# A change to a kernel

A Trainium2 kernel in Tile for eight cores. Each change is traced through the code before it is run; then its result is given, and at the end why.

## The inputs

From the reference program:

~~~python
D_MODEL = 1024
BATCH = 1
SEQ = 256
DEPTH = 2
CHUNK = 64
Q_BLOCK = 128
HEAD_DIM = 64
N_HEADS_DIFF = 4
N_HEADS_SB = 4
N_HEADS_FOX = 4
DIFF_VDIM = 2 * HEAD_DIM
WIDTH_DIFF = N_HEADS_DIFF * DIFF_VDIM
WIDTH_SB = N_HEADS_SB * HEAD_DIM
WIDTH_FOX = N_HEADS_FOX * HEAD_DIM
N_BRANCH = 3
ROPE_THETA = 10000.0
N_EXPERTS = 8
TOP_K = 2
D_FF = 3584
ALPHA = (2 * DEPTH) ** 0.25
BETA = (8 * DEPTH) ** -0.25
N_DENSE = (DEPTH + 1) // 2
N_MOE = DEPTH // 2
SPLIT_SIZES = (
    N_HEADS_DIFF * 2 * HEAD_DIM,
    N_HEADS_DIFF * 2 * HEAD_DIM,
    WIDTH_DIFF,
    WIDTH_SB, WIDTH_SB, WIDTH_SB,
    WIDTH_FOX, WIDTH_FOX, WIDTH_FOX,
    N_HEADS_FOX,
    N_BRANCH * D_MODEL,
)
N_IN = sum(SPLIT_SIZES)
kernel_name = "hybrid_diff_stickbreak_fox_moe_deepnorm"
~~~

The reference program's inputs, by name, type and shape, before any split over the cores:

~~~text
x: bfloat16 [1, 256, 1024]
ln_in_g: bfloat16 [1024]
ln_in_b: bfloat16 [1024]
w_in: bfloat16 [2, 1024, 6148]
b_forget: bfloat16 [2, 4]
lam_q1: bfloat16 [2, 64]
lam_k1: bfloat16 [2, 64]
lam_q2: bfloat16 [2, 64]
lam_k2: bfloat16 [2, 64]
diff_norm_g: bfloat16 [2, 128]
w_up_diff: bfloat16 [2, 512, 1024]
w_up_sb: bfloat16 [2, 256, 1024]
w_up_fox: bfloat16 [2, 256, 1024]
w_out: bfloat16 [2, 1024, 1024]
ln_mix_g: bfloat16 [2, 1024]
ln_mix_b: bfloat16 [2, 1024]
ln_ffn_g: bfloat16 [2, 1024]
ln_ffn_b: bfloat16 [2, 1024]
w_gate_dense: bfloat16 [1, 1024, 3584]
w_up_dense: bfloat16 [1, 1024, 3584]
w_down_dense: bfloat16 [1, 3584, 1024]
w_router: bfloat16 [1, 1024, 8]
b_router: bfloat16 [1, 8]
w_gate_moe: bfloat16 [1, 8, 1024, 3584]
w_up_moe: bfloat16 [1, 8, 1024, 3584]
w_down_moe: bfloat16 [1, 8, 3584, 1024]
~~~

## The kernel

This version passes the check below.

~~~python
import math
import numpy as np
import concourse.bass as bass
from concourse import mybir
S = 256
D = 1024
DFF = 3584
FFC = DFF // 8
NIN = 6148
ALPHA = 4.0 ** 0.25
AF = mybir.ActivationFunctionType
AL = mybir.AluOpType
AX = mybir.AxisListType
GROUPS = [list(range(8))]
ALL = ("core_a", "core_b", "hbm")
def input_shard_spec():
    return {
        "w_up_diff": (None, None, ALL),
        "w_up_sb": (None, None, ALL),
        "w_up_fox": (None, None, ALL),
        "w_out": (None, ALL, None),
        "w_gate_dense": (None, None, ALL),
        "w_up_dense": (None, None, ALL),
        "w_down_dense": (None, ALL, None),
        "w_gate_moe": (None, ALL, None, None),
        "w_up_moe": (None, ALL, None, None),
        "w_down_moe": (None, ALL, None, None),
    }
def _tables():
    import ml_dtypes
    inv = 10000.0 ** (-np.arange(32, dtype=np.float32) / 32)
    ang = np.arange(S, dtype=np.float32)[:, None] * inv[None, :]
    p = np.arange(128)
    cos = np.cos(ang)[:, p % 32].T
    sin = np.sin(ang)[:, p % 32].T * np.where(p % 64 < 32, -1.0, 1.0)[:, None]
    cf = np.zeros((2, 128, 644), np.float32)
    cf[0, :, 0:256] = cos
    cf[0, :, 256:512] = sin[p ^ 32]
    cf[1, :, 0:256] = 1.0
    cf[0, :, 512:640] = 1.0
    cf[1, :, 576:640] = 1.0
    cf[0, :, 640:644] = [1.0, 0.0, -0.5, 0.0]
    cf[1, :, 640:644] = [0.0, 1.0, 0.0, 0.0]
    neg = -1e30
    cb = np.zeros((2, 128, 384), np.float32)
    k = np.arange(128)
    cb[0, :, 0:128] = np.where(k[None] // 64 <= k[:, None] // 64, 0, neg)
    cb[1, :, 0:128] = np.where(k[None] <= k[:, None], 0, neg)
    cb[:, :, 128:256] = np.where(k[:, None] < k[None], 0, neg)
    cb[:, p, 256 + (p ^ 32)] = 1.0
    eye = np.eye(128, dtype=np.float32)
    j = np.arange(128)
    cg = np.zeros((128, 384), np.float32)
    cg[:, 0:128] = -(j[:, None] >= j[None, :]).astype(np.float32)
    cg[:, 128:256] = -(j[:, None] <= j[None, :]).astype(np.float32)
    cg[:, 256:384] = -1.0
    es = np.zeros((8, 128, 8), np.float32)
    for c in range(8):
        es[c, :, c] = 1.0
    tb = np.zeros((128, 512), np.float32)
    tb[:, 0:128] = (j[:, None] < j[None, :]).astype(np.float32)
    tb[:, 128:256] = 1.0
    tb[:, 256:512] = np.arange(256)[None]
    lsel = np.zeros((2, 256), np.float32)
    lsel[0, 0:128] = 1.0
    lsel[1, 128:256] = 1.0
    b = ml_dtypes.bfloat16
    return cf, cb.astype(b), cg, es, tb.astype(b), lsel, eye.astype(b)
def kernel(tc, ins, outs):
    nc = tc.nc
    bf = mybir.dt.bfloat16
    f32 = mybir.dt.float32
    pid = nc.sync.partition_id()
    sf = nc.sync.snap(pid // 4)
    head = nc.sync.snap(pid % 4)
    h64 = nc.sync.snap(head * 64)
    hd64 = nc.sync.snap(head * 64 * (1 - sf))
    cf_np, cb_np, cg_np, es_np, tb_np, lsel_np, eye_np = _tables()
    d_cf = nc.inline_tensor(cf_np, name="tab_cf")
    d_id = nc.inline_tensor(eye_np, name="tab_id")
    d_cb = nc.inline_tensor(cb_np, name="tab_cb")
    d_cg = nc.inline_tensor(cg_np, name="tab_cg")
    d_es = nc.inline_tensor(es_np, name="tab_es")
    d_tb = nc.inline_tensor(tb_np, name="tab_tb")
    d_ls = nc.inline_tensor(lsel_np, name="tab_ls")
    from contextlib import ExitStack
    with ExitStack() as st:
        big = st.enter_context(tc.sbuf_pool(name="big", bufs=1))
        act = st.enter_context(tc.sbuf_pool(name="act", bufs=1))
        pp = st.enter_context(tc.psum_pool(name="pp", bufs=7))
        pw_ = st.enter_context(tc.psum_pool(name="pwarm", bufs=1))
        stm = ExitStack()
        mix = stm.enter_context(tc.sbuf_pool(name="mix", bufs=1))
        con = wrk = mix
        def bank(dt=f32, n=512):
            return pp.tile([128, n], dt, tag="bank", name="bank")
        def ld(out, in_, after=None, eng=None):
            d = (eng or nc.sync).dma_start(out=out, in_=in_)
            if after is not None:
                tc.add_manual_dep(d.ins, after.ins.name, mybir.DependencyInfo(mybir.DependencyClass.Sync, mybir.DependencyReason.DATA), reason="pace")
            return d
        sched = st.enter_context(tc.manual_schedule(engines={mybir.EngineType.SP}))
        nc.scalar.preload_act_table_set("natural_log_exp_and_others")
        xa = con.tile([128, 2, D], bf, tag="mt", name="xa")
        xsrc = ins["x"][0].rearrange("(t p) f -> t p f", p=128)
        ld(out=xa[:, 0, :], in_=xsrc[0])
        ld(out=xa[:, 1, :], in_=xsrc[1], eng=nc.scalar)
        idt = act.tile([128, 128], bf, name="idt")
        ld(out=idt[:], in_=d_id[:, :])
        ident = idt[:]
        xt = con.tile([32, D], bf, tag="sg", name="xt")
        wtile = act.tile([128, 512], bf, name="wtile")
        nc.vector.memset(wtile[:], 0.5)
        wbank = pw_.tile([128, 512], f32, name="wbank")
        onest = act.tile([128, 128], bf, name="onest")
        nc.vector.memset(onest[:], 1.0 / 1024)
        onesm = onest[:]
        def warm(n, cols=512):
            for _ in range(n):
                tc.keep_in_program_order(nc.tensor.matmul(wbank[:, 0:cols], onesm, wtile[:, 0:cols], start=True, stop=True))
        warm(8)
        prow = con.tile([82, 128], bf, name="prow")
        prow0 = con.tile([16, 128], bf, name="prow0")
        ld(out=prow0[0:8, :], in_=ins["ln_in_g"][:].rearrange("(c f) -> c f", f=128), eng=nc.scalar)
        ld(out=prow0[8:16, :], in_=ins["ln_in_b"][:].rearrange("(c f) -> c f", f=128), eng=nc.scalar)
        WQ = 385
        KB = 1024
        OFF_DN = 90 * KB
        lamt = con.tile([2, 4, 64], bf, name="lamt")
        lsel = con.tile([2, 256], f32, name="lsel")
        small = [(lamt[:, i, :], ins[nm][:, :]) for i, nm in enumerate(("lam_q1", "lam_k1", "lam_q2", "lam_k2"))]
        small.append((lsel[:], d_ls[:, :]))
        for i, nm in enumerate(("ln_mix_g", "ln_mix_b", "ln_ffn_g", "ln_ffn_b")):
            small.append((prow[16 * i : 16 * i + 16, :], ins[nm][:, :].rearrange("l (c f) -> (l c) f", f=128)))
        small.append((prow[64:66, :], ins["diff_norm_g"][:, :]))
        def load_qkv(l, after=None):
            w = mix.tile([128, 8, WQ], bf, tag="wqkv", name=f"wqkv{l}")
            wi = ins["w_in"][l]
            for i, (bd, bs) in enumerate(((0, 1536), (64, 2304), (512, 1792), (576, 2560), (1024, 2048), (1088, 2816))):
                off = h64 + hd64 + sf * (bs - bd) + bd
                ld(out=w[:, :, 64 * i : 64 * i + 64], in_=wi[:, bass.ds(off, 64)].rearrange("(k p) f -> p k f", p=128), after=after)
                for _ in range(min(2, len(small))):
                    ld(*small.pop(0))
            ld(out=w[:, :, 384:385], in_=wi[:, bass.ds(head + 3072, 1)].rearrange("(k p) f -> p k f", p=128), after=after)
            return w
        def load_gates(l, after=None):
            w = mix.tile([128, 8, 384], bf, tag="wgt", name=f"wgt{l}")
            for b in range(3):
                ld(out=w[:, :, b * 128 : b * 128 + 128],
                   in_=ins["w_in"][l][:, bass.ds(pid * 128 + (3076 + b * 1024), 128)].rearrange("(k p) f -> p k f", p=128), after=after)
            return w
        wsf = con.tile([128, 2, 4, 128], bf, name="wsf")
        nc.gpsimd.memset(wsf[64:128, 0], 0.0)
        nc.gpsimd.memset(wsf[0:64, 1], 0.0)
        def load_mix(l, after=None):
            wu = con.tile([128, 4, 128], bf, tag="wu", name=f"wu{l}")
            ld(out=wu[:], in_=ins["w_up_diff"][l].rearrange("(h p) f -> p h f", p=128), after=after)
            ld(out=wsf[0:64, 0], in_=ins["w_up_sb"][l].rearrange("(h p) f -> p h f", p=64), after=after)
            ld(out=wsf[64:128, 1], in_=ins["w_up_fox"][l].rearrange("(h p) f -> p h f", p=64), after=after)
            wo = con.tile([128, D], bf, tag="wo", name=f"wo{l}")
            ld(out=wo[:], in_=ins["w_out"][l], after=after)
            return wu, wo
        wq = [load_qkv(0), None]
        ld(out=xt[:], in_=ins["x"][0, bass.ds(pid * 32, 32), :])
        cf = con.tile([128, 644], f32, name="cf")
        ld(out=cf[:], in_=d_cf[bass.ds(sf, 1), :, :].rearrange("o p f -> p (o f)"))
        cb = con.tile([128, 384], bf, name="cb")
        ld(out=cb[:], in_=d_cb[bass.ds(sf, 1), :, :].rearrange("o p f -> p (o f)"))
        cg = con.tile([128, 384], f32, name="cg")
        ld(out=cg[:], in_=d_cg[:, :])
        sel, nsel, srms = cf[:, 640:641], cf[:, 641:642], cf[:, 642:643]
        vat = [con.tile([128, 2, 128], bf, name=f"vat{l}") for l in range(2)]
        for l in range(2):
            nc.gpsimd.memset(vat[l][:], 0.0)
        bfg = con.tile([1, 2], bf, name="bfg")
        ld(out=bfg[:], in_=ins["b_forget"][:, bass.ds(head, 1)].rearrange("l o -> o l"))
        wg = [load_gates(0), None]
        wmix = [load_mix(0), None]
        wdgu = big.tile([128, 8, 2 * FFC], bf, offset=OFF_DN, name="wdgu")
        wdd = big.tile([128, 4, D], bf, offset=OFF_DN + 14 * KB, name="wdd")
        tb = act.tile([128, 512], bf, name="tb")
        ld(out=tb[:], in_=d_tb[:, :])
        esel = act.tile([128, 8], f32, name="esel")
        ld(out=esel[:], in_=d_es[bass.ds(pid, 1), :, :].rearrange("o p f -> p (o f)"))
        wr = act.tile([128, 8, 8], bf, name="wr")
        ld(out=wdgu[:, :, 0:448], in_=ins["w_gate_dense"][0].rearrange("(k p) f -> p k f", p=128))
        ld(out=wdgu[:, :, 512:896], in_=ins["w_up_dense"][0][:, 0:384].rearrange("(k p) f -> p k f", p=128))
        ld(out=wdgu[:, :, 448:512], in_=ins["w_up_dense"][0][:, 384:448].rearrange("(k p) f -> p k f", p=128))
        ld(out=wr[:], in_=ins["w_router"][0].rearrange("(k p) f -> p k f", p=128))
        brt = act.tile([1, 8], bf, name="brt")
        ld(out=brt[:], in_=ins["b_router"][:, :])
        ones1 = act.tile([1, 128], bf, name="ones1")
        nc.vector.memset(ones1[:], 1.0)
        onesv = con.tile([128, 128], bf, name="onesv")
        nc.vector.memset(onesv[:], 1.0 / 128)
        eps5 = act.tile([128, 1], f32, name="eps5")
        nc.vector.memset(eps5[:], 1e-5)
        eps6 = con.tile([128, 1], f32, name="eps6")
        nc.vector.memset(eps6[:], 1e-6)
        prm0 = act.tile([128, 16], f32, name="prm0")
        pt0 = bank(bf, 1024)
        nc.tensor.transpose(pt0[:, 0:16], prow0[:], ident[0:16, 0:16])
        nc.vector.tensor_copy(prm0[:], pt0[:, 0:16])
        st6 = con.tile([128, 2, 2, 6], f32, name="st6")
        mv = con.tile([128, 2, 2], f32, name="mv")
        lnx = con.tile([128, 2], f32, name="lnx")
        rsx = con.tile([128, 2], f32, name="rsx")
        xn = con.tile([128, 2, D], bf, tag="th", name="xn")
        def new_hT():
            return [act.tile([128, 4, S], bf, tag=f"hT{i}", name=f"hT{i}") for i in range(2)]
        def feat(tiles):
            return lambda c: tiles[c // 4][:, c % 4, :]
        hT = feat(new_hT())
        for t in range(2):
            for j in range(2):
                nc.vector.bn_stats(st6[:, t, j, :], xa[:, t, j * 512 : j * 512 + 512])
            nc.vector.bn_aggr(mv[:, t, :], st6[:, t, :, :])
            nc.scalar.activation(lnx[:, t : t + 1], mv[:, t, 1:2], AF.Ln, bias=eps5[:])
            nc.scalar.activation(rsx[:, t : t + 1], lnx[:, t : t + 1], AF.Exp, scale=-0.5)
            nc.vector.tensor_scalar(out=xn[:, t, :], in0=xa[:, t, :], scalar1=mv[:, t, 0:1], scalar2=rsx[:, t : t + 1], op0=AL.subtract, op1=AL.mult)
        for i in range(4):
            b = bank(bf, 1024)
            for j in range(2):
                c = 2 * i + j
                for t in range(2):
                    nc.tensor.transpose(b[:, j * 256 + t * 128 : j * 256 + t * 128 + 128], xn[:, t, c * 128 : c * 128 + 128], ident)
            for j in range(2):
                c = 2 * i + j
                if i % 2 == 0:
                    nc.vector.tensor_scalar(out=hT(c), in0=b[:, j * 256 : j * 256 + 256], scalar1=prm0[:, c : c + 1], scalar2=prm0[:, 8 + c : 9 + c], op0=AL.mult, op1=AL.add)
                else:
                    nc.scalar.activation(hT(c), b[:, j * 256 : j * 256 + 256], AF.Identity, scale=prm0[:, c : c + 1], bias=prm0[:, 8 + c : 9 + c])
        prm = act.tile([128, 82], f32, name="prm")
        def col8(i):
            return prm[:, i * 8 : i * 8 + 8].unsqueeze(2).to_broadcast([128, 8, 32])
        WA, WB, WC = 2, 2, 10
        def exchange(pairs, **kw):
            with tc.collective(replica_groups=GROUPS, shared_outs=[o[:] for o, _ in pairs], sems=len(pairs)) as cc:
                incs = [cc.remote_dma_broadcast_einops(o[:], src, remote_sem=sem, **kw) for (o, src), sem in zip(pairs, cc.sems)]
                for (o, _), sem, inc in zip(pairs, cc.sems, incs):
                    cc.wait_inc(sem, inc, acquire=[o[:]])
        def pl_act(name):
            return tc.keep_in_program_order(nc.scalar.preload_act_table_set(name))
        def layernorm(zp, gi, bi, outs_, filler=None):
            zb = act.tile([128, 2, 8, 32], bf, name="zb")
            nc.scalar.copy(zb[:, 0, 0:4, :].rearrange("p c t -> p (c t)"), zp[0])
            nc.scalar.activation(zb[:, 1, 0:4, :].rearrange("p c t -> p (c t)"), zp[0], AF.Square)
            nc.vector.tensor_copy(zb[:, 0, 4:8, :].rearrange("p c t -> p (c t)"), zp[1])
            nc.vector.tensor_tensor(out=zb[:, 1, 4:8, :], in0=zb[:, 0, 4:8, :], in1=zb[:, 0, 4:8, :], op=AL.mult)
            ps = bank()
            for c in range(8):
                m = nc.tensor.matmul(ps[:, 0:64].rearrange("p (a t) -> p a t", a=2), onesm, zb[:, :, c, :], start=c == 0, stop=c == 7)
                if c == 0:
                    tc.keep_in_program_order(m)
            if filler:
                filler()
            mom = act.tile([128, 2, 32], f32, name="mom")
            nc.vector.tensor_copy(mom[:].rearrange("p a t -> p (a t)"), ps[:, 0:64])
            mean = mom[:, 0, :]
            m2 = act.tile([128, 32], f32, name="m2")
            nc.vector.tensor_tensor(out=m2[:], in0=mean, in1=mean, op=AL.mult)
            t1 = act.tile([128, 8, 32], f32, name="t1")
            var = act.tile([128, 32], f32, name="var")
            nc.vector.tensor_tensor(out=var[:], in0=mom[:, 1, :], in1=m2[:], op=AL.subtract)
            for i in range(2):
                nc.vector.tensor_tensor(out=t1[:, 4 * i : 4 * i + 4, :], in0=zp[i].rearrange("p (c t) -> p c t", c=4), in1=mean.unsqueeze(1).to_broadcast([128, 4, 32]), op=AL.subtract)
            lnv = act.tile([128, 32], f32, name="lnv")
            nc.scalar.activation(lnv[:], var[:], AF.Ln, bias=eps5[:])
            rstd = act.tile([128, 32], f32, name="rstd")
            nc.scalar.activation(rstd[:], lnv[:], AF.Exp, scale=-0.5)
            t2 = act.tile([128, 8, 32], f32, name="t2")
            for i in range(2):
                cs = slice(4 * i, 4 * i + 4)
                nc.vector.tensor_tensor(out=t2[:, cs, :], in0=t1[:, cs, :], in1=col8(gi)[:, cs, :], op=AL.mult)
            t3 = act.tile([128, 8, 32], f32, tag="t1", name="t3")
            for i in range(2):
                cs = slice(4 * i, 4 * i + 4)
                nc.vector.tensor_tensor(out=t3[:, cs, :], in0=t2[:, cs, :], in1=rstd[:].unsqueeze(1).to_broadcast([128, 4, 32]), op=AL.mult)
            for i in range(2):
                cs = slice(4 * i, 4 * i + 4)
                a = nc.vector.tensor_tensor(out=outs_[i], in0=t3[:, cs, :], in1=col8(bi)[:, cs, :], op=AL.add)
            return a, t3
        def gather_h(zp, gi, bi, hook=None):
            hs = [act.tile([128, 4, 32], bf, tag=f"hs{i}", name=f"hs{i}") for i in range(2)]
            res = act.tile([128, 8, 32], f32, tag="res", name="res")
            a, t3 = layernorm(zp, gi, bi, [h[:] for h in hs], lambda: warm(WC))
            tiles = new_hT()
            exchange([(tiles[i], hs[i][:]) for i in range(2)], repeat="R p c t -> S p c (R t)")
            a = nc.vector.tensor_tensor(out=res[:], in0=t3[:], in1=col8(bi), op=AL.add)
            if hook:
                hook(a)
            return feat(tiles), res
        def residual_psum(res):
            zp = [bank(), bank()]
            for i in range(2):
                m = nc.tensor.matmul(zp[i][:, 0:128], aident[:], res[:, 4 * i : 4 * i + 4, :].rearrange("p c t -> p (c t)"), start=True, stop=False, skip_group_check=True)
                tc.keep_in_program_order(m)
            return [b[:, 0:128] for b in zp]
        def new_send():
            return [act.tile([128, 8, 4, 32], bf, tag=f"send{i}", name=f"send{i}") for i in range(2)]
        def send_copy(send, i, b, scale=1.0):
            o = send[i // 2][:, :, 2 * (i % 2) : 2 * (i % 2) + 2, :].rearrange("p s c t -> p c s t")
            src = b[:].rearrange("p (c s t) -> p c s t", c=2, s=8)
            if i % 2 == 0:
                return nc.vector.tensor_scalar(out=o, in0=src, scalar1=scale, scalar2=None, op0=AL.mult)
            return nc.scalar.activation(o, src, AF.Copy, scale=scale)
        def reduce_partials(send, a, res, hook=None):
            recv = [act.tile([128, 8, 4, 32], bf, tag=f"recv{i}", name=f"recv{i}") for i in range(2)]
            a = pl_act("natural_log_exp_and_others")
            if hook:
                hook(a)
            zp = residual_psum(res)
            warm(WA)
            exchange([(recv[i], send[i][:]) for i in range(2)], rearrange="R p S c t -> S p R c t")
            for i in range(2):
                for r in range(8):
                    nc.tensor.matmul(zp[i], ident, recv[i][:, r, :, :].rearrange("p c t -> p (c t)"), start=False, stop=r == 7, skip_group_check=True)
            warm(WB)
            return zp
        aident = act.tile([128, 128], f32, name="aident")
        nlam = con.tile([128, 2], f32, name="nlam")
        gdn = con.tile([128, 2], f32, name="gdn")
        def parameters():
            pt = bank(bf, 1024)
            nc.tensor.transpose(pt[:, 0:66], prow[0:66, :], ident[0:66, 0:66])
            nc.vector.tensor_copy(prm[:, 16:82], pt[:, 0:66])
            nc.vector.tensor_copy(prm[:, 0:16], prm0[:])
            lp = con.tile([2, 2, 64], f32, name="lp")
            nc.vector.tensor_tensor(out=lp[:], in0=lamt[:, 0::2, :], in1=lamt[:, 1::2, :], op=AL.mult)
            ls2 = con.tile([2, 2], f32, name="ls2")
            nc.vector.tensor_reduce(ls2[:], lp[:], axis=AX.X, op=AL.add)
            le2 = con.tile([2, 2], f32, name="le2")
            nc.scalar.activation(le2[:], ls2[:], AF.Exp)
            ldif = con.tile([2, 1], f32, name="ldif")
            nc.vector.tensor_tensor(out=ldif[:], in0=le2[:, 1:2], in1=le2[:, 0:1], op=AL.subtract)
            plam = bank()
            for l in range(2):
                li = 0.8 - 0.6 * math.exp(-0.3 * l)
                nc.tensor.matmul(plam[:, l : l + 1], lsel[:, l * 128 : l * 128 + 128], ldif[:], start=True, stop=True)
                nc.vector.tensor_scalar(out=nlam[:, l : l + 1], in0=plam[:, l : l + 1], scalar1=-li, scalar2=sel, op0=AL.add, op1=AL.mult)
                nc.vector.tensor_scalar(out=nlam[:, l : l + 1], in0=nlam[:, l : l + 1], scalar1=nsel, scalar2=None, op0=AL.add)
                nc.vector.tensor_scalar(out=gdn[:, l : l + 1], in0=prm[:, 80 + l : 81 + l], scalar1=1.0 - li, scalar2=sel, op0=AL.mult, op1=AL.mult)
                nc.vector.tensor_scalar(out=gdn[:, l : l + 1], in0=gdn[:, l : l + 1], scalar1=nsel, scalar2=None, op0=AL.add)
        res0 = act.tile([128, 8, 32], f32, tag="res", name="res")
        def input_residual():
            px = bank(bf, 1024)
            for c in range(8):
                nc.tensor.transpose(px[:, c * 32 : c * 32 + 32], xt[:, c * 128 : c * 128 + 128], ident[0:32, 0:32])
            nc.vector.tensor_scalar(out=aident[:], in0=ident, scalar1=ALPHA, scalar2=None, op0=AL.mult)
            layernorm([px[:, 0:128], px[:, 128:256]], 0, 1, [res0[:, 0:4, :], res0[:, 4:8, :]])
        def mixer(l, hT, res, h_up=None, h_red=None, h_mid=None):
            w = wq[l]
            def proj(ps, lo, hi, lhs, rhs, start_bank):
                a = None
                for c in range(8):
                    m = nc.tensor.matmul(ps[:, lo:hi], lhs(c), rhs(c), start=(c == 0 and start_bank), stop=c == 7, skip_group_check=True)
                    a = a or m
                return a
            hc = lambda c: hT(c)
            pq, pk = bank(), bank()
            for hf in range(2):
                for b, lo in ((pq, 0), (pk, 128)):
                    for c in range(4 * hf, 4 * hf + 4):
                        nc.tensor.matmul(b[:, 0:256], w[:, c, lo : lo + 128], hT(c), start=c == 0, stop=c == 7)
            pv = bank()
            def values(t):
                proj(pv, t * 256, t * 256 + 129, lambda c: hT(c)[:, t * 128 : t * 128 + 128], lambda c: w[:, c, 256:385], t == 0)
                nc.tensor.matmul(pv[:, t * 256 + 128 : t * 256 + 129], ones1[:], bfg[:, l : l + 1], start=False, stop=True, skip_group_check=True)
            qr = wrk.tile([128, 512], bf, name="qr")
            rope = []
            for i, src in enumerate((pq, pk)):
                qc = wrk.tile([128, 256], bf, name=f"qc{i}")
                qs = wrk.tile([128, 256], bf, name=f"qs{i}")
                nc.vector.tensor_tensor(out=qc[:], in0=src[:, 0:256], in1=cf[:, 0:256], op=AL.mult)
                nc.vector.tensor_tensor(out=qs[:], in0=src[:, 0:256], in1=cf[:, 256:512], op=AL.mult)
                rope.append((qc, qs))
            values(0)
            for i, (qc, qs) in enumerate(rope):
                b = bank()
                nc.tensor.matmul(b[:, 0:256], ident, qc[:], start=True, stop=False)
                nc.tensor.matmul(b[:, 0:256], cb[:, 256:384], qs[:], start=False, stop=True)
                if i == 0:
                    nc.scalar.activation(qr[:, 0:256], b[:, 0:256], AF.Copy, scale=0.125)
                else:
                    nc.vector.tensor_copy(qr[:, 256:512], b[:, 0:256])
            values(1)
            pg = [bank(), bank()]
            def gate(b):
                for c in range(8):
                    nc.tensor.matmul(pg[b // 2][:, (b % 2) * 256 : (b % 2) * 256 + 256], wg[l][:, c, b * 128 : b * 128 + 128], hT(c), start=c == 0, stop=c == 7)
            q, k = qr[:, 0:256], qr[:, 256:512]
            fp = pv[:].rearrange("p (t f) -> p t f", t=2)[:, :, 128]
            fa = wrk.tile([128, 2], f32, name="fa")
            nc.scalar.activation(fa[:], fp, AF.Abs)
            fe = wrk.tile([128, 2], f32, name="fe")
            nc.scalar.activation(fe[:], fa[:], AF.Exp, scale=-1.0)
            fl = wrk.tile([128, 2], f32, name="fl")
            nc.scalar.activation(fl[:], fe[:], AF.Ln, bias=1.0)
            lf = wrk.tile([128, 2], f32, name="lf")
            nc.vector.scalar_tensor_tensor(out=lf[:], in0=fp, scalar=0.0, in1=fl[:], op0=AL.min, op1=AL.subtract)
            lfb = wrk.tile([128, 2, 128], f32, name="lfb")
            nc.vector.tensor_scalar(out=lfb[:], in0=lf[:].unsqueeze(2).to_broadcast([128, 2, 128]), scalar1=nsel, scalar2=None, op0=AL.mult)
            vp = pv[:].rearrange("p (t f) -> p t f", t=2)
            v = wrk.tile([128, 2, 128], bf, name="v")
            nc.scalar.copy(v[:], vp[:, :, 0:128])
            va = vat[l]
            nc.gpsimd.tensor_scalar(out=va[:, :, 0:64], in0=v[:, :, 0:64], scalar1=nsel, scalar2=None, op0=AL.mult)
            v0 = wrk.tile([128, 2, 128], bf, name="v0")
            nc.gpsimd.tensor_scalar(out=v0[:], in0=v[:], scalar1=sel, scalar2=None, op0=AL.mult)
            v1 = wrk.tile([128, 2, 128], bf, name="v1")
            nc.gpsimd.tensor_tensor(out=v1[:], in0=v[:], in1=cf[:, 512:640].unsqueeze(1).to_broadcast([128, 2, 128]), op=AL.mult)
            mm = nc.tensor.matmul
            kw = dict(skip_group_check=True)
            psb = bank()
            mm(psb[:, 0:128], ident, cb[:, 128:256], start=True, stop=False, **kw)
            mm(psb[:, 256:384], ident, cb[:, 128:256], start=False, stop=False, **kw)
            mm(psb[:, 0:256], k[0:64, 0:128], q[0:64, :], start=False, stop=False, **kw)
            mm(psb[:, 256:384], k[0:64, 128:256], q[0:64, 128:256], start=False, stop=False, **kw)
            ss = []
            for m in range(2):
                b = bank()
                r = slice(64 * m, 64 * m + 64)
                mm(b[:, 0:128], ident, cb[:, 0:128], start=True, stop=False, **kw)
                mm(b[:, 256:384], ident, cb[:, 0:128], start=False, stop=False, **kw)
                mm(b[:, 0:128], q[r, 0:128], k[r, 0:128], start=False, stop=m == 0, **kw)
                mm(b[:, 128:384], q[r, 128:256], k[r, 0:256], start=False, stop=m == 0, **kw)
                if m == 1:
                    mm(b[:, 0:128], lfb[:, 0, :], cg[:, 128:256], start=False, stop=True, **kw)
                    mm(b[:, 128:384], lfb[:, 0, :], cg[:, 128:384], start=False, stop=False, **kw)
                    mm(b[:, 256:384], lfb[:, 1, :], cg[:, 128:256], start=False, stop=True, **kw)
                ss.append(b)
            if l == 1:
                gate(0)
            sa = wrk.tile([128, 384], f32, name="sa")
            nc.scalar.activation(sa[:], psb[:, 0:384], AF.Abs)
            se = wrk.tile([128, 384], f32, name="se")
            nc.scalar.activation(se[:], sa[:], AF.Exp, scale=-1.0)
            sl = wrk.tile([128, 384], f32, name="sl")
            nc.scalar.activation(sl[:], se[:], AF.Ln, bias=1.0)
            su = wrk.tile([128, 384], f32, name="su")
            nc.vector.scalar_tensor_tensor(out=su[:], in0=psb[:, 0:384], scalar=0.0, in1=sl[:], op0=AL.max, op1=AL.add)
            mm(psb[:, 0:384], cg[:, 0:128], su[:], start=False, stop=False, **kw)
            mm(psb[:, 128:256], cg[:, 256:384], su[:, 256:384], start=False, stop=True, **kw)
            if h_mid:
                parameters()
            gate(l)
            sat = wrk.tile([128, 384], bf, name="sat")
            nc.scalar.activation(sat[:], psb[:, 0:384], AF.Exp)
            nmx = wrk.tile([128, 2, 2], f32, name="nmx")
            ssum = wrk.tile([128, 2, 2], f32, name="ssum")
            rs = wrk.tile([128, 2, 2], f32, name="rs")
            pr = wrk.tile([128, 2, 384], bf, name="pr")
            dg = wrk.tile([128, 2, 2, 128], bf, name="dg")
            wT = wrk.tile([128, 2, 384], bf, name="wT")
            po = bank()
            for m in range(2):
                for qi, (lo, hi) in enumerate(((0, 128), (128, 384))):
                    nc.vector.tensor_reduce(nmx[:, m, qi : qi + 1], ss[m][:, lo:hi], axis=AX.X, op=AL.max, negate=True)
                    nc.scalar.activation(pr[:, m, lo:hi], ss[m][:, lo:hi], AF.Exp, bias=nmx[:, m, qi : qi + 1], accum_out=ssum[:, m, qi : qi + 1])
                nc.vector.reciprocal(rs[:, m, :], ssum[:, m, :])
                for qi in range(2):
                    if m == 0:
                        nc.vector.tensor_scalar(out=dg[:, m, qi, :], in0=ident, scalar1=rs[:, m, qi : qi + 1], scalar2=None, op0=AL.mult)
                    else:
                        nc.vector.tensor_scalar(out=dg[:, m, qi, :], in0=ident, scalar1=rs[:, m, qi : qi + 1], scalar2=nlam[:, l : l + 1], op0=AL.mult, op1=AL.mult)
            for m in range(2):
                pT = bank()
                for i, qi in enumerate((0, 1, 1)):
                    mm(pT[:, 128 * i : 128 * i + 128], pr[:, m, 128 * i : 128 * i + 128], dg[:, m, qi, :], start=True, stop=True, **kw)
                if m == 0:
                    nc.scalar.copy(wT[:, m, :], pT[:, 0:384])
                    if l == 0:
                        gate(1)
                else:
                    nc.vector.tensor_copy(wT[:, m, :], pT[:, 0:384])
            terms = [(va, sat), (v0, wT[:, 0, :]), (v1, wT[:, 1, :])]
            first = True
            for vv, ww in terms:
                for kb, wl, ol, n in ((0, 0, 0, 256), (1, 256, 128, 128)):
                    mm(po[:, ol : ol + n], vv[:, kb, :], ww[:, wl : wl + n], start=first, stop=vv is v1, **kw)
                    first = False
            osq = wrk.tile([128, 256], bf, name="osq")
            nc.scalar.activation(osq[:], po[:, 0:256], AF.Square)
            pms = bank()
            mm(pms[:, 0:256], onesv[:], osq[:], start=True, stop=True)
            lms = wrk.tile([128, 256], f32, name="lms")
            nc.scalar.activation(lms[:], pms[:, 0:256], AF.Ln, bias=eps6[:])
            rms = wrk.tile([128, 256], f32, name="rms")
            ex = nc.scalar.activation(rms[:], lms[:], AF.Exp, scale=srms)
            osend = [mix.tile([128, 128], bf, tag=f"osend{t}", name=f"osend{t}") for t in range(2)]
            for t in range(2):
                r = slice(t * 128, t * 128 + 128)
                a = nc.vector.scalar_tensor_tensor(out=osend[t][:], in0=po[:, r], scalar=gdn[:, l : l + 1], in1=rms[:, r], op0=AL.mult, op1=AL.mult)
            gate(2)
            warm(6)
            wu, wo = wmix[l]
            oall = [mix.tile([128, 8, 128], bf, tag=f"oall{t}", name=f"oall{t}") for t in range(2)]
            exchange([(oall[t], osend[t][:]) for t in range(2)], repeat="R p q -> S p R q")
            ctx = tc.issue_after(ex.ins)
            ctx.__enter__()
            a = pl_act("silu_and_others")
            if h_up:
                h_up(a)
            th = wrk.tile([128, 3, 256], f32, tag="th", bufs=1, name="th")
            g0 = nc.scalar.activation(th[:, 0:2, :].rearrange("p b t -> p (b t)"), pg[0][:], AF.Tanh, scale=0.5)
            nc.scalar.activation(th[:, 2, :], pg[1][:, 0:256], AF.Tanh, scale=0.5)
            ctx.__exit__(None, None, None)
            if h_mid:
                h_mid()
            pu = [bank(), bank()]
            mg = wrk.tile([128, 256], bf, name="mg")
            mt = wrk.tile([128, 2, 3, 128], f32, tag="mt", bufs=1, name="mt")
            ma = wrk.tile([128, 2, 128], f32, name="ma")
            for t in range(2):
                r = slice(t * 128, t * 128 + 128)
                for b in range(3):
                    for h in range(4):
                        mm(pu[t][:, b * 128 : b * 128 + 128], wu[:, h, :] if b == 0 else wsf[:, b - 1, h, :], oall[t][:, h if b == 0 else 4 + h, :], start=h == 0, stop=h == 3, **kw)
            warm(2)
            mtt = lambda t: nc.vector.scalar_tensor_tensor(out=mt[:, t], in0=th[:, :, t * 128 : t * 128 + 128], scalar=1.0, in1=pu[t][:, 0:384].rearrange("p (b t) -> p b t", b=3), op0=AL.add, op1=AL.mult)
            mta = lambda t: nc.vector.tensor_tensor(out=ma[:, t, :], in0=mt[:, t, 0, :], in1=mt[:, t, 1, :], op=AL.add)
            mtg = lambda t: nc.vector.tensor_tensor(out=mg[:, t * 128 : t * 128 + 128], in0=ma[:, t, :], in1=mt[:, t, 2, :], op=AL.add)
            for f in (mtt, mta, mtg):
                f(0)
            for f in (mtt, mta, mtg):
                f(1)
            bks = [bank() for _ in range(4)]
            for t in range(2):
                for i in range(4):
                    for j in range(2):
                        f = (2 * i + j) * 128
                        mm(bks[i][:, j * 256 + t * 128 : j * 256 + t * 128 + 128], wo[:, f : f + 128], mg[:, t * 128 : t * 128 + 128], start=True, stop=True, **kw)
            send = new_send()
            for i in range(4):
                a = send_copy(send, i, bks[i], 0.5)
            return reduce_partials(send, a, res, h_red)
        def dn_d(a):
            ld(out=wdd[:, 0:3, :], in_=ins["w_down_dense"][0][0:384, :].rearrange("(k p) f -> p k f", p=128), after=a)
            ld(out=wdd[:, 3, :], in_=ins["w_down_dense"][0][320:448, :], after=a)
        wme = {}
        moe_q = [(nm, j, i) for j in range(7) for nm in ("w_gate_moe", "w_up_moe") for i in range(2)]
        def moe_load(n, a):
            for _ in range(min(n, len(moe_q))):
                nm, j, i = moe_q.pop(0)
                if (nm, j) not in wme:
                    wme[nm, j] = big.tile([128, 8, 512], bf, offset=8 * KB * len(wme), name=f"{nm}{j}")
                ld(out=wme[nm, j][:, :, i * 256 : i * 256 + 256], in_=ins[nm][0, 0, :, j * 512 + i * 256 : j * 512 + i * 256 + 256].rearrange("(k p) f -> p k f", p=128), after=a)
        def window(n, *first):
            def hook(a):
                for f in first:
                    f(a)
                moe_load(n, a)
            return hook
        def load_qkv1(a):
            wq[1] = load_qkv(1, a)
        def load_mix1(a):
            wg[1] = load_gates(1, a)
            wmix[1] = load_mix(1, a)
        zz = mixer(0, hT, res0, window(1, dn_d), window(2), input_residual)
        hT, res = gather_h(zz, 2, 4, window(4, load_qkv1))
        pl_act("silu_and_others")
        aT = mix.tile([128, 4, 256], bf, tag="aT", name="aT")
        nc.gpsimd.memset(aT[0:64, 3, :], 0.0)
        for m in (0, 1, 2, 3):
            b = bank()
            for j, f in enumerate((128 * m, 512 + 128 * m) if m < 3 else (384,)):
                for c in range(8):
                    nc.tensor.matmul(b[:, j * 256 : j * 256 + 256], wdgu[:, c, f : f + 128], hT(c), start=c == 0, stop=c == 7)
            sg = wrk.tile([128, 256], f32, tag="sg", name="sg")
            if m < 3:
                nc.scalar.activation(sg[:], b[:, 0:256], AF.Silu)
                nc.vector.tensor_tensor(out=aT[:, m, :], in0=sg[:], in1=b[:, 256:512], op=AL.mult)
            else:
                nc.scalar.activation(sg[64:128, :], b[0:64, 0:256], AF.Silu)
                nc.vector.tensor_tensor(out=aT[64:128, 3, :], in0=sg[64:128, :], in1=b[64:128, 0:256], op=AL.mult)
        send = new_send()
        for i in range(4):
            b = bank()
            for j in range(2):
                f = (2 * i + j) * 128
                for k in range(4):
                    nc.tensor.matmul(b[:, j * 256 : j * 256 + 256], wdd[:, k, f : f + 128], aT[:, k, :], start=k == 0, stop=k == 3)
            a = send_copy(send, i, b)
        zz = reduce_partials(send, a, res, window(2))
        hT, res = gather_h(zz, 6, 8, window(4, load_mix1))
        zz = mixer(1, hT, res, window(3), window(2))
        stm.close()
        moe = st.enter_context(tc.sbuf_pool(name="moe", bufs=1, reuse_waits="tile"))
        hT, res = gather_h(zz, 3, 5, window(99))
        pl_act("silu_and_others")
        wdn = {}
        pl = bank()
        for t in range(2):
            for c in range(8):
                nc.tensor.matmul(pl[:, t * 8 : t * 8 + 8], hT(c)[:, t * 128 : t * 128 + 128], wr[:, c, :], start=c == 0, stop=False, skip_group_check=True)
            nc.tensor.matmul(pl[:, t * 8 : t * 8 + 8], ones1[:], brt[:], start=False, stop=True, skip_group_check=True)
        ht = moe.tile([128, 2, D], bf, name="ht")
        for i in range(2):
            for t in range(2):
                b = bank(bf, 1024)
                for c in range(4):
                    nc.tensor.transpose(b[:, c * 128 : c * 128 + 128], hT(4 * i + c)[:, t * 128 : t * 128 + 128], ident)
                if i + t < 2:
                    nc.scalar.copy(ht[:, t, i * 512 : i * 512 + 512], b[:, 0:512])
        mx8 = moe.tile([128, 2, 8], f32, name="mx8")
        for t in range(2):
            nc.vector.max(mx8[:, t, :], pl[:, t * 8 : t * 8 + 8])
        lsl = moe.tile([128, 2, 8], f32, name="lsl")
        nc.vector.tensor_tensor(out=lsl[:], in0=pl[:, 0:16].rearrange("p (t e) -> p t e", t=2), in1=esel[:].unsqueeze(1).to_broadcast([128, 2, 8]), op=AL.mult)
        le = moe.tile([128, 2], f32, name="le")
        nc.vector.tensor_reduce(le[:], lsl[:], axis=AX.X, op=AL.add)
        selb = moe.tile([128, 2], bf, name="selb")
        nc.vector.tensor_tensor(out=selb[:], in0=le[:], in1=mx8[:, :, 1], op=AL.is_ge)
        sel = moe.tile([128, 2], f32, name="sel")
        nc.vector.tensor_tensor(out=sel[:], in0=le[:], in1=mx8[:, :, 1], op=AL.is_ge)
        ppos = bank()
        nc.tensor.matmul(ppos[:, 0:1], tb[:, 0:128], selb[:, 0:1], start=True, stop=True, skip_group_check=True)
        nc.tensor.matmul(ppos[:, 1:2], tb[:, 0:128], selb[:, 1:2], start=True, stop=False, skip_group_check=True)
        nc.tensor.matmul(ppos[:, 1:2], tb[:, 128:256], selb[:, 0:1], start=False, stop=True, skip_group_check=True)
        nc.vector.tensor_copy(ht[:, 1, 512:1024], b[:, 0:512])
        pos = moe.tile([128, 2], f32, name="pos")
        nc.vector.tensor_copy(pos[:], ppos[:, 0:2])
        so = moe.tile([128, 2, 256], bf, name="so")
        for lo in (0, 128):
            for t in range(2):
                nc.vector.tensor_scalar(out=so[:, t, lo : lo + 128], in0=tb[:, 256 + lo : 384 + lo], scalar1=pos[:, t : t + 1], scalar2=sel[:, t : t + 1], op0=AL.is_equal, op1=AL.mult)
        def expert(s0):
            hg = moe.tile([128, 8, 128], bf, name=f"hg{s0}", tag="hgy")
            for i in range(4):
                b = bank()
                for j in range(2):
                    c = 2 * i + j
                    for t in range(2):
                        nc.tensor.matmul(b[:, j * 128 : j * 128 + 128], ht[:, t, c * 128 : c * 128 + 128], so[:, t, s0 : s0 + 128], start=t == 0, stop=t == 1)
                if i % 2 == 0:
                    nc.vector.tensor_copy(hg[:, 2 * i : 2 * i + 2, :].rearrange("p c s -> p (c s)"), b[:, 0:256])
                else:
                    nc.scalar.copy(hg[:, 2 * i : 2 * i + 2, :].rearrange("p c s -> p (c s)"), b[:, 0:256])
            aM = moe.tile([128, 28, 128], bf, name=f"aM{s0}", tag="aM")
            for j in range(7):
                bg, bu = bank(), bank()
                for nm, b in (("w_gate_moe", bg), ("w_up_moe", bu)):
                    for i in range(4):
                        for c in range(8):
                            nc.tensor.matmul(b[:, i * 128 : i * 128 + 128], wme[nm, j][:, c, i * 128 : i * 128 + 128], hg[:, c, :], start=c == 0, stop=c == 7)
                if j == 0:
                    ws = moe.tile([128, 2], f32, name="ws")
                    nc.vector.tensor_tensor(out=ws[:], in0=mx8[:, :, 0], in1=mx8[:, :, 1], op=AL.add)
                    wd = moe.tile([128, 2], f32, name="wd")
                    nc.vector.scalar_tensor_tensor(out=wd[:], in0=ws[:], scalar=-0.5, in1=le[:], op0=AL.mult, op1=AL.add)
                    wt = moe.tile([128, 2], f32, name="wt")
                    nc.scalar.activation(wt[:], wd[:], AF.Tanh)
                    wv = moe.tile([128, 2], f32, name="wv")
                    nc.vector.tensor_scalar(out=wv[:], in0=wt[:], scalar1=0.5, scalar2=0.5, op0=AL.mult, op1=AL.add)
                    whl = moe.tile([128, 2, 2], bf, name="whl")
                    nc.vector.tensor_copy(whl[:, :, 0], wv[:])
                    nc.vector.tensor_tensor(out=whl[:, :, 1], in0=wv[:], in1=whl[:, :, 0], op=AL.subtract)
                    pws = bank()
                    for t in range(2):
                        nc.tensor.matmul(pws[:, 0:2], so[:, t, s0 : s0 + 128], whl[:, t, :], start=t == 0, stop=t == 1)
                    wsl = moe.tile([128, 1], f32, name=f"wsl{s0}", tag="wsl")
                    nc.vector.tensor_reduce(wsl[:], pws[:, 0:2], axis=AX.X, op=AL.add)
                    pst = bank(bf, 1024)
                    for t in range(2):
                        nc.tensor.transpose(pst[:, t * 128 : t * 128 + 128], so[:, t, s0 : s0 + 128], ident)
                    sT = moe.tile([128, 256], bf, name=f"sT{s0}", tag="sT")
                    nc.vector.tensor_copy(sT[:], pst[:, 0:256])
                sg = moe.tile([128, 512], bf, tag="sg", name="sg", bufs=2)
                nc.scalar.activation(sg[:], bg[:], AF.Silu)
                nc.vector.tensor_tensor(out=aM[:, 4 * j : 4 * j + 4, :].rearrange("p j t -> p (j t)"), in0=sg[:], in1=bu[:], op=AL.mult)
            yg = moe.tile([128, D], bf, name=f"yg{s0}", tag="hgy")
            send = new_send()
            parts = ((0, 512), (512, 768), (768, 1024))
            py = [bank() for _ in parts]
            def scatter(i):
                lo, hi = parts[i]
                nc.vector.tensor_scalar(out=yg[:, lo:hi], in0=py[i][:, 0 : hi - lo], scalar1=wsl[:], scalar2=None, op0=AL.mult)
                for c in range(lo // 128, hi // 128):
                    b = bank()
                    nc.tensor.matmul(b[:, 0:256], yg[:, c * 128 : c * 128 + 128], sT[:], start=True, stop=True)
                    o = send[c // 4][:, :, c % 4, :]
                    src = b[:, 0:256].rearrange("p (s t) -> p s t", s=8)
                    if c % 2 == 0:
                        nc.vector.tensor_copy(o, src)
                    else:
                        a = nc.scalar.copy(o, src)
                return a
            for i, (lo, hi) in enumerate(parts):
                for k in range(28):
                    nc.tensor.matmul(py[i][:, 0 : hi - lo], aM[:, k, :], wdn[lo // 512, k // 4][:, k % 4, lo % 512 : lo % 512 + hi - lo], start=k == 0, stop=k == 27)
                    if i > 0 and k == 9:
                        scatter(i - 1)
            return send, scatter(2)
        for i in range(2):
            for k in range(7):
                t = moe.tile([128, 4, 512], bf, name=f"wdn{i}_{k}")
                ld(out=t[:], in_=ins["w_down_moe"][0, 0, k * 512 : k * 512 + 512, i * 512 : i * 512 + 512].rearrange("(k p) f -> p k f", p=128))
                wdn[i, k] = t
        send, a = expert(0)
        zz = reduce_partials(send, a, res)
        ho = [moe.tile([128, 4, 32], bf, name=f"ho{i}") for i in range(2)]
        layernorm(zz, 7, 9, [h[:] for h in ho])
        fin = [moe.tile([32, 512], bf, tag="sg", bufs=2, name=f"fin{i}") for i in range(2)]
        for i in range(2):
            b = bank(bf, 1024)
            for c in range(4):
                nc.tensor.transpose(b[0:32, c * 128 : c * 128 + 128], ho[i][:, c, :], ident)
            if i == 0:
                nc.vector.tensor_copy(fin[i][:], b[0:32, 0:512])
            else:
                nc.scalar.copy(fin[i][:], b[0:32, 0:512])
        fall = [big.tile([32, 8, 512], bf, offset=8 * KB * i, name=f"fall{i}") for i in range(2)]
        exchange([(fall[i], fin[i][:]) for i in range(2)], repeat="R p f -> S p R f")
        dst = outs[0][0].rearrange("(r p) f -> p r f", p=32)
        nc.sync.dma_start(out=dst[:, :, 0:512], in_=fall[0][:])
        nc.scalar.dma_start(out=dst[:, :, 512:1024], in_=fall[1][:])
~~~

## The check

Each version is built for the chip and then run in the instruction-level simulator with its race detector on. The run must end, and the outputs must be finite and agree with the reference within bounds. A version can fail by a data race, a semaphore race, a deadlock, NaN or inf, wrong values, a read of memory that it has not written, or a refusal by the build. The simulator fills memory that was never written with NaN and refuses most reads of bytes that still belong to an earlier tile. Tile gives a tile its slot at its first write; tiles of one tag take their slots in the order in which the code first writes them, while other ready work may be reordered; a deadlock over slots is found when the kernel is built.

## Change 1, to the kernel above

~~~diff
--- before.py
+++ after.py
@@ -109,6 +109,7 @@
         ld(out=idt[:], in_=d_id[:, :])
         ident = idt[:]
         xt = con.tile([32, D], bf, tag="sg", name="xt")
+        ld(out=xt[:], in_=ins["x"][0, bass.ds(pid * 32, 32), :])
         wtile = act.tile([128, 512], bf, name="wtile")
         nc.vector.memset(wtile[:], 0.5)
         wbank = pw_.tile([128, 512], f32, name="wbank")
@@ -161,7 +162,6 @@
             ld(out=wo[:], in_=ins["w_out"][l], after=after)
             return wu, wo
         wq = [load_qkv(0), None]
-        ld(out=xt[:], in_=ins["x"][0, bass.ds(pid * 32, 32), :])
         cf = con.tile([128, 644], f32, name="cf")
         ld(out=cf[:], in_=d_cf[bass.ds(sf, 1), :, :].rearrange("o p f -> p (o f)"))
         cb = con.tile([128, 384], bf, name="cb")
@@ -231,6 +231,7 @@
                 else:
                     nc.scalar.activation(hT(c), b[:, j * 256 : j * 256 + 256], AF.Identity, scale=prm0[:, c : c + 1], bias=prm0[:, 8 + c : 9 + c])
         prm = act.tile([128, 82], f32, name="prm")
+        nc.vector.tensor_copy(prm[:, 0:16], prm0[:])
         def col8(i):
             return prm[:, i * 8 : i * 8 + 8].unsqueeze(2).to_broadcast([128, 8, 32])
         WA, WB, WC = 2, 2, 10
@@ -324,7 +325,6 @@
             pt = bank(bf, 1024)
             nc.tensor.transpose(pt[:, 0:66], prow[0:66, :], ident[0:66, 0:66])
             nc.vector.tensor_copy(prm[:, 16:82], pt[:, 0:66])
-            nc.vector.tensor_copy(prm[:, 0:16], prm0[:])
             lp = con.tile([2, 2, 64], f32, name="lp")
             nc.vector.tensor_tensor(out=lp[:], in0=lamt[:, 0::2, :], in1=lamt[:, 1::2, :], op=AL.mult)
             ls2 = con.tile([2, 2], f32, name="ls2")
@@ -348,7 +348,7 @@
                 nc.tensor.transpose(px[:, c * 32 : c * 32 + 32], xt[:, c * 128 : c * 128 + 128], ident[0:32, 0:32])
             nc.vector.tensor_scalar(out=aident[:], in0=ident, scalar1=ALPHA, scalar2=None, op0=AL.mult)
             layernorm([px[:, 0:128], px[:, 128:256]], 0, 1, [res0[:, 0:4, :], res0[:, 4:8, :]])
-        def mixer(l, hT, res, h_up=None, h_red=None, h_mid=None):
+        def mixer(l, hT, res, h_up=None, h_red=None):
             w = wq[l]
             def proj(ps, lo, hi, lhs, rhs, start_bank):
                 a = None
@@ -441,7 +441,7 @@
             nc.vector.scalar_tensor_tensor(out=su[:], in0=psb[:, 0:384], scalar=0.0, in1=sl[:], op0=AL.max, op1=AL.add)
             mm(psb[:, 0:384], cg[:, 0:128], su[:], start=False, stop=False, **kw)
             mm(psb[:, 128:256], cg[:, 256:384], su[:, 256:384], start=False, stop=True, **kw)
-            if h_mid:
+            if l == 0:
                 parameters()
             gate(l)
             sat = wrk.tile([128, 384], bf, name="sat")
@@ -505,8 +505,6 @@
             g0 = nc.scalar.activation(th[:, 0:2, :].rearrange("p b t -> p (b t)"), pg[0][:], AF.Tanh, scale=0.5)
             nc.scalar.activation(th[:, 2, :], pg[1][:, 0:256], AF.Tanh, scale=0.5)
             ctx.__exit__(None, None, None)
-            if h_mid:
-                h_mid()
             pu = [bank(), bank()]
             mg = wrk.tile([128, 256], bf, name="mg")
             mt = wrk.tile([128, 2, 3, 128], f32, tag="mt", bufs=1, name="mt")
@@ -556,7 +554,8 @@
         def load_mix1(a):
             wg[1] = load_gates(1, a)
             wmix[1] = load_mix(1, a)
-        zz = mixer(0, hT, res0, window(1, dn_d), window(2), input_residual)
+        input_residual()
+        zz = mixer(0, hT, res0, window(1, dn_d), window(2))
         hT, res = gather_h(zz, 2, 4, window(4, load_qkv1))
         pl_act("silu_and_others")
         aT = mix.tile([128, 4, 256], bf, tag="aT", name="aT")
~~~

### Trace

1. The hunks, in order.
 - The `xt` load on `nc.sync` moves from after `load_qkv(0)` to just after `xt = con.tile([32, D], bf, tag="sg", name="xt")`.
 - The old `xt` load goes.
 - `prm[:, 0:16] <- prm0` now follows the input layernorm; it touches 16 f32 columns.
 - The same copy leaves `parameters()`.
 - `mixer` loses `h_mid`.
 - The guard of `parameters()` becomes `l == 0`.
 - The `h_mid()` call after the Tanh activations goes.
 - `input_residual()` runs before `mixer(0, ...)`, touching `px`, `ps`, `aident`, `res0` and the layernorm temporaries.

2. The early load. Does `pid` exist there? `pid = nc.sync.partition_id()` is set at the top and the load is on `nc.sync`. Rows are `pid * 32`, so core 0 reads 0..31, core 3 reads 96..127 and core 7 reads 224..255 of 256. The tile is [32, 1024] bf16 and the source slice has the same shape. SP has a manual order: `xa` half 0, `idt`, `xt`, then the weights. The load waits on no `after`. The first occupant of tag `sg` is still `xt`; the dense `sg` comes later, after the transposes that read `xt`. In bounds and independent.

3. The parameter columns. Does `layernorm(..., 0, 1, ...)` read `prm` before it is written? `col8(0)` is columns 0..7 and `col8(1)` is 8..15. The writer is now `nc.vector.tensor_copy(prm[:, 0:16], prm0[:])`, traced after `prm0` receives `pt0[:, 0:16]` and before `input_residual()`. The later `prm[:, 16:82]` copy in `parameters()` covers disjoint columns. `gdn` reads columns 80 and 81, and later layernorms use groups 2..9, columns 16..79; all follow `parameters()` in mixer 0. Every column has one writer ahead of its readers.

4. Could `parameters()` now be skipped or doubled? Formerly the hook was truthy only in the call with `input_residual`, the layer 0 call. `l == 0` selects the same call. `nlam` and `gdn` are filled there for both layers before layer 0 reads column 0 and layer 1 reads column 1. The arguments shift safely: `window(1, dn_d)` is still `h_up`, `window(2)` still `h_red`; the mixer 1 call never passed a third hook.

5. Names needed at the new call: `layernorm`, `res0`, `aident`, `eps5`, `onesm` and `ident` are all defined above it. `aident` is written there and first read by `residual_psum`, after mixer 0 builds its send tiles. `res0` has tag `res`; the next `res` is written in `gather_h` after the residual matmuls have read it. Both orders are dependencies on the tiles themselves.

6. PSUM slots. Seven `bank` slots exist. Before the call come `pt0` and four transposed banks. Now `px` and `ps` follow, making seven tiles before `pq`. Thus `pq` takes whichever slot is released first. The first tile, `pt0`, depends only on the `prm0` copy; the four banks end with the `hT` writes, whose inputs precede everything in the mixer. `px` ends after both `t1` subtractions, `ps` after the `mom` copy. Does any of these wait on a later bank? `ps` needs `zb`, which needs `px`; `px` needs `xt` and `ident`. None needs `pq` or mixer data, so no cycle forms. Inside the mixer there are now two fewer tiles while `pg` is held.

7. Kept program order. `layernorm` pins its `c == 0` matmul; the preceding pinned ones are `warm(8)` on `wbank`, needing only memsets. The later pinned `warm(6)` follows. The pinned matmul waits on `xt` transposes, not on `warm(6)`. On ScalarE the moment code uses Ln and Exp, now before `pl_act("silu_and_others")` rather than after it; the Trainium skill's ScalarE page says the set `natural_log_exp_and_others` holds both, and that is the set preloaded first.

8. Temporaries. `t3` shares tag `t1` with one slot: `t2` consumes `t1` before `t3` writes. `zb`, `mom` and `t2` recur only in `gather_h`, much later. `px` is read by ScalarE and VectorE on one bank; the Trainium skill's PSUM page warns of collisions there, while the Tile dependencies serialise two engines on a bank of one tensor. Operands are 128 partitions starting at 0, and no new dtype or shape appears. `zp` remains bf16 PSUM, read only.

9. The hook removed after `ctx.__exit__` lay outside the `issue_after` block, and no wait of the exchange goes with it. Forecast: the riskiest new access is `col8(0)` reading `prm` ahead of `parameters()`, closed by the moved `prm[:, 0:16]` copy. Arithmetic is unchanged and no slot cycle was found, so a pass is expected.

Verdict before the run: it passes the check (chance of passing: 93 in 100).

### Result

The version passed the check.

## Why change 1 passed

A near version read memory that it had not written, or went out of bounds:

~~~text
concourse.bass_interp.WorkerFailure: Worker process crashed during simulation: 1 (exit code 1), 2 (exit code 1), 3 (exit code 1), 4 (exit code 1), 5 (exit code 1), 6 (exit code 1), 7 (exit code 1), 8 (exit code 1)
Worker 1 raised RuntimeError: Attempt to read data for sbuf tensor prm_255 (id: 44) accessed memory that's uninitialized
(The other workers' errors are in this exception's `raised`, and on stderr.)
~~~

From that version to this one:

~~~diff
--- before.py
+++ after.py
@@ -232,4 +232,5 @@
                     nc.scalar.activation(hT(c), b[:, j * 256 : j * 256 + 256], AF.Identity, scale=prm0[:, c : c + 1], bias=prm0[:, 8 + c : 9 + c])
         prm = act.tile([128, 82], f32, name="prm")
+        nc.vector.tensor_copy(prm[:, 0:16], prm0[:])
         def col8(i):
             return prm[:, i * 8 : i * 8 + 8].unsqueeze(2).to_broadcast([128, 8, 32])
@@ -325,5 +326,4 @@
             nc.tensor.transpose(pt[:, 0:66], prow[0:66, :], ident[0:66, 0:66])
             nc.vector.tensor_copy(prm[:, 16:82], pt[:, 0:66])
-            nc.vector.tensor_copy(prm[:, 0:16], prm0[:])
             lp = con.tile([2, 2, 64], f32, name="lp")
             nc.vector.tensor_tensor(out=lp[:], in0=lamt[:, 0::2, :], in1=lamt[:, 1::2, :], op=AL.mult)
~~~

The place most easily broken is the first `layernorm`, now called through `input_residual()` before `mixer(0, ...)`. It reads `col8(0)` and `col8(1)`, that is `prm` columns 0 to 15, while `parameters()` still runs inside the mixer.

The line that keeps it right is `nc.vector.tensor_copy(prm[:, 0:16], prm0[:])`, placed directly after `prm` is made. `prm0` was filled from `pt0[:, 0:16]` earlier still. Tile tracks dependencies in traced order, so a reader traced before any writer has nothing to wait for.

The near version left that copy in `parameters()`, behind the call. Its run stopped with `sbuf tensor prm_255` "accessed memory that's uninitialized". The two versions differ only in where that copy stands, so the message is tied to it. The reader is likely the `t2` multiplication with `col8(gi)`, the first use of `prm` in `layernorm`; the message does not name it.

Before the change the same layernorm ran from `h_mid()`, late in mixer 0, after `parameters()` had made the copy. Columns 16 to 81 stay with `parameters()`, and their readers (`gdn`, and layernorm groups 2 to 9) are traced after it.

The rule comes from the check: a version can fail by a read of memory that it has not written.

On a chip. No chip run of this version is shown, and a pass in the simulator leaves that open.

The trace in hindsight. Step 3 decided it: it named the 16 columns, their new writer and the early reader, which is the fault the near version shows.

Step 6 is right in its count, "making seven tiles before `pq`": `pt0`, four transposed banks, `px` and `ps` give 1 + 4 + 2 = 7. Its "two fewer tiles while `pg` is held" is loose: mixer 0 does take two fewer tiles, but `h_mid()` stood after both Tanh reads of `pg`, so in code order `px` and `ps` came after the last use of `pg`. Step 8 is false in two places, neither of which touches the result. `zb`, `mom` and `t2` recur not only in `gather_h` but also in the last direct call, `layernorm(zz, 7, 9, [h[:] for h in ho])`. Not all operands have 128 partitions: the moved transposes read `xt`, which has 32, with `ident[0:32, 0:32]`.

The pass settles for the simulator the doubts over slots in step 6 and pinned order in step 7.

To carry over. When a call is moved ahead of the routine that fills a shared parameter tile, check column by column that each range the call reads has a writer traced before it.
